# A change to a kernel

A Trainium2 kernel in raw Bass. Each change is traced through the code before it is run; then its result is given, and at the end why.

## The inputs

From the reference program:

~~~python
D_MODEL = 2048
BATCH = 1
SEQ = 256
DEPTH = 1
HEAD_DIM = 128
N_MIX_HEADS = D_MODEL // HEAD_DIM
N_HEADS_A = 4
N_HEADS_B = 6
N_HEADS_C = 6
DILATED_PATTERNS = ((128, 1), (512, 4), (2048, 16))
C_HEADS_PER_PATTERN = N_HEADS_C // len(DILATED_PATTERNS)
OUT_WIDTH = (N_HEADS_A + N_HEADS_B + C_HEADS_PER_PATTERN) * HEAD_DIM
MOBA_BLOCK = 256
MOBA_TOPK = 3
MOBA_Q_CHUNK = 64
SB_Q_BLOCK = 128
ROPE_THETA = 10000.0
MEM_LEN = 256
CROSS_HEADS = 4
CROSS_HEAD_DIM = 128
D_FF = 4 * D_MODEL
RMS_EPS = 1e-6
NEG_INF = -1e30
kernel_name = "hybrid_moba_stickbreak_dilated_block"
_drawn_inputs = setup_inputs
def setup_inputs(seed: int = 0) -> dict:
    key = jax.random.key(seed)
    ks = jax.random.split(key, 17)
    f32 = jnp.float32
    def nrm(k, shape, scale):
        return jax.random.normal(k, shape, f32) * scale
    def gain(k, shape):
        return 1.0 + 0.02 * jax.random.normal(k, shape, f32)
    cw = CROSS_HEADS * CROSS_HEAD_DIM
    return {
        "x": nrm(ks[0], (BATCH, SEQ, D_MODEL), 1.0),
        "mem": nrm(ks[1], (BATCH, MEM_LEN, D_MODEL), 1.0),
        "g_mix": gain(ks[2], (DEPTH, D_MODEL)),
        "w_in": nrm(ks[3], (DEPTH, D_MODEL, 3 * N_MIX_HEADS * HEAD_DIM), D_MODEL ** -0.5),
        "g_out_a": gain(ks[4], (DEPTH, N_HEADS_A * HEAD_DIM)),
        "g_out_b": gain(ks[5], (DEPTH, N_HEADS_B * HEAD_DIM)),
        "g_out_c": gain(ks[6], (DEPTH, C_HEADS_PER_PATTERN * HEAD_DIM)),
        "w_out": nrm(ks[7], (DEPTH, OUT_WIDTH, D_MODEL), OUT_WIDTH ** -0.5),
        "g_cross": gain(ks[8], (DEPTH, D_MODEL)),
        "g_mem": gain(ks[9], (D_MODEL,)),
        "w_cq": nrm(ks[10], (DEPTH, D_MODEL, cw), D_MODEL ** -0.5),
        "w_ckv": nrm(ks[11], (DEPTH, D_MODEL, 2 * cw), D_MODEL ** -0.5),
        "w_co": nrm(ks[12], (DEPTH, cw, D_MODEL), cw ** -0.5),
        "g_mlp": gain(ks[13], (DEPTH, D_MODEL)),
        "w_up": nrm(ks[14], (DEPTH, D_MODEL, D_FF), D_MODEL ** -0.5),
        "w_down": nrm(ks[15], (DEPTH, D_FF, D_MODEL), D_FF ** -0.5),
        "g_final": gain(ks[16], (D_MODEL,)),
    }
def setup_inputs(seed=0):
    import zlib
    import numpy as np
    out = dict(_drawn_inputs(seed))
    spreads = {}
    factors = {'g_out_a': 6.711,
     'g_out_b': 5.355,
     'g_out_c': 8.0,
     'g_cross': 8.0,
     'g_mem': 8.0,
     'g_mlp': 10.331,
     'g_final': 8.506}
    for name, (base, spread) in spreads.items():
        noise = np.random.default_rng([zlib.crc32(name.encode()), seed]).standard_normal(out[name].shape)
        drawn = base * np.exp(spread * noise) if base else spread * noise
        out[name] = __import__('jax').numpy.asarray(drawn.astype(out[name].dtype))
    for name, factor in factors.items():
        out[name] = (out[name] * factor).astype(out[name].dtype)
    return out
~~~

## The kernel

This version passes the check below. Parts that the changes do not touch are left out, as marked.

~~~python
from contextlib import ExitStack
import concourse.bass as bass
import numpy as np
from concourse import mybir
D = 2048
T = 256
P = 128
HEADS_A, HEADS_B, HEADS_C = 4, 6, 6
PATTERNS = ((128, 1), (512, 4), (2048, 16))
HEADS = HEADS_A + HEADS_B + HEADS_C
CROSS = 4
D_FF = 4 * D
# ... lines 13 to 16 left out
KT = D // P
QT = T // P
MIX_C = HEADS_C // len(PATTERNS)
MIX = HEADS_A + HEADS_B + MIX_C
QUARTER = D_FF // 4 // P
CHUNK = KT * P
HALF = CHUNK // 2
CAUSAL = P + T
# ... lines 25 to 34 left out
JOB_CO = JOB_MV + GROUP_V
JOB_MLP = JOB_CO + CROSS
JOBS = JOB_MLP + 4 * 2 * QUARTER
# ... lines 38 to 41 left out
OUT_BC = OUT_MK + CROSS
OUT_OA = OUT_BC + KT
OUT_CQ = OUT_OA + KT
OUT_MV = OUT_CQ + CROSS
OUT_CR = OUT_MV + QT
OUT_CO = OUT_CR + CROSS
# ... lines 48 to 53 stand in the diff
GAINS = G_FINAL + KT
SLOT_B, SLOT_C = 0, 4 * HEADS_A
SLOTS = SLOT_C + 2 * HEADS_C
SLOT_MK, SLOT_MV, SLOT_OA, SLOT_CQ = SLOT_C, SLOT_C + CROSS, SLOT_C + 2 * CROSS, 0
def slot_a(n):
# ... lines 59 to 63 left out
def build(nc, x_in, mem_in, wqk_in, wv_in, wmk_in, wmv_in, wbc_in, woa_in, wcq_in, wco_in,
# ... lines 65 to 67 left out
    with ExitStack() as ctx:
        def sb(name, shape, dt=F32):
            return ctx.enter_context(nc.sbuf_tensor(name, shape, dt))
        def sem(name):
            return ctx.enter_context(nc.semaphore(name))
        x = sb("x", [P, KT, T])
        part_a = sb("part_a", [P, KT, 2, T], F32R)
        part_b = sb("part_b", [P, KT, 2, T], F32R)
# ... lines 76 to 84 stand in the diff
        spare = sb("spare", [P, 2, T])
        acc = sb("acc", [P, T])
        squares = sb("squares", [P, 2, T])
# ... lines 88 to 93 stand in the diff
        score = [flat[:, h * CAUSAL:(h + 1) * CAUSAL] for h in range(2)]
        soft = [flat[:, (2 + h) * CAUSAL:(3 + h) * CAUSAL] for h in range(2)]
        weight = [flat[:, (4 + h) * CAUSAL:(5 + h) * CAUSAL] for h in range(2)]
        scores_c = flat[:, 0:3 * CAUSAL].rearrange("p (g n) -> p g n", g=3)
        weights_c = flat[:, 3 * CAUSAL:6 * CAUSAL].rearrange("p (g n) -> p g n", g=3)
        held = 6 * CAUSAL
# ... lines 100 to 102 left out
        score_a = [values[:, 0, 512 + n * CAUSAL:512 + (n + 1) * CAUSAL] for n in range(2)]
        weight_a = [values[:, 0, 512 + n * CAUSAL:512 + (n + 1) * CAUSAL] for n in range(2, 4)]
        flat_v = values[:, :, :].rearrange("p t n -> p (t n)")
        cross_p = [flat_v[:, h * 512:(h + 1) * 512] for h in range(2)]
        cross_w = [flat_v[:, (2 + h) * 512:(3 + h) * 512] for h in range(4)]
        cross_peak = flat_v[:, 3072:3080]
# ... lines 109 to 114 stand in the diff
            "p (t n) -> p t n", t=QT)
        bank = [ctx.enter_context(nc.psum_tensor(f"bank{n}", [P, 512], F32)) for n in range(BANKS)]
        extra = [ctx.enter_context(nc.psum_tensor(f"extra{n}", [P, 512], F32)) for n in range(4)]
        landed = [sem(f"landed{n}") for n in range(4)]
        high_ready = sem("high_ready")
        low_ready = sem("low_ready")
        half_done = sem("half_done")
        taken = sem("taken")
        first_landed = [sem(f"first_landed{n}") for n in range(4)]
        second_landed, second_ready = sem("second_landed"), sem("second_ready")
        wide_moved, wide_added, x_wide = sem("wide_moved"), sem("wide_added"), sem("x_wide")
        x_landed = [sem(f"x_landed{n}") for n in range(KT // 2)]
# ... lines 127 to 130 left out
        last_square = sem("last_square")
# ... lines 132 to 136 left out
        z_ready, abs_ready, exp_ready, ln_ready, soft_ready, logw_ready, w_ready = (
            sem("z_ready"), sem("abs_ready"), sem("exp_ready"), sem("ln_ready"), sem("soft_ready"),
            sem("logw_ready"), sem("w_ready"))
        masked_c, peak_c, exp_c, inv_c, prob_c, w_c = (
            sem(n) for n in ("masked_c", "peak_c", "exp_c", "inv_c", "prob_c", "w_c"))
        masked_a, peak_a, exp_a, inv_a, prob_a, w_a = (
            sem(n) for n in ("masked_a", "peak_a", "exp_a", "inv_a", "prob_a", "w_a"))
        merged, merged_high, merged_low = sem("merged"), sem("merged_high"), sem("merged_low")
        x1_high, x1_low, x2_high, x2_low = sem("x1_high"), sem("x1_low"), sem("x2_high"), sem("x2_low")
        cross_s, cross_max, cross_neg, cross_exp, cross_inv, cross_prob = (
            sem(n) for n in ("cross_s", "cross_max", "cross_neg", "cross_exp", "cross_inv", "cross_prob"))
        cross_t, cross_wt, cross_o, cross_high = (
            sem(n) for n in ("cross_t", "cross_wt", "cross_o", "cross_high"))
        up_moved, up_added, act_ready, sq_ready, hid_high, hid_low = (
# ... lines 151 to 156 stand in the diff
        def by(i, n=4):
# ... lines 158 to 163 stand in the diff
            def load(src, off, job, cols=CHUNK):
                if job >= 4:
                    sp.wait_ge(low_ready, off(2) + (2 * job - 6))
                sp.dma_start(staged[:, job % 4, 0:cols], src).then_inc(landed[job % 4], 16)
            def stream(src, job, count, cols=CHUNK):
                with sp.Fori(0, count // 4) as i:
                    for s in range(4):
                        load(src[i * 4 + s, :, 0:cols], by(i), job + s, cols)
            def load_cols(job, first, last, signal):
                sp.dma_start(staged[:, job, first:last], wv_in[job, :, first:last]).then_inc(signal, 16)
# ... lines 174 to 184 left out
            with sp.Fori(0, 3) as i:
                for s in range(4):
                    load(wv_in[i * 4 + (4 + s), :, :], by(i), 4 + s)
            stream(wqk_in, JOB_B, 2 * HEADS)
            stream(wmk_in, JOB_MK, CROSS)
            sp.wait_ge(o_ready, 1 + 5)
            sp.dma_start(x[:, :, :], x_in).then_inc(x_again, 16)
            stream(wbc_in, JOB_BC, KT // 2)
            stream(woa_in, JOB_OA, KT // 4)
# ... lines 194 to 205 stand in the diff
            sp.wait_ge(stored, 16 * len(out_tiles))
# ... lines 207 to 213 stand in the diff
        def _(pool):
            def clear(norm):
                if norm:
                    pool.wait_ge(sum_ready, norm)
                nc.gpsimd.memset(acc[:, :], 0.0).then_inc(acc_clear, 1)
                pool.wait_ge(acc_clear, norm + 1)
            def add_square(tile, norm, t, off=0):
# ... lines 221 to 223 left out
                nc.gpsimd.tensor_tensor(squares[:, 0, :], tile, tile, ALU.mult).then_inc(sq_made, 1)
# ... lines 225 to 256 left out
            for t in range(HEADS_A):
                pool.wait_ge(o_taken, 1 + HEADS_B + MIX_C + t + 1)
                add_square(qk[:, SLOT_OA + t, :], N_A, t)
            for t in range(HEADS_B + MIX_C, MIX):
                merge_low(t)
            for norm in (N_X1, N_X2):
# ... lines 263 to 268 stand in the diff
                    pool.wait_ge(taken, i * 4 + (OUT_LAST + s + 1))
                    add_square(x[:, i * 4 + s, :], N_LAST, s, i * 4)
            for t in range(KT - 4, KT - 1):
                pool.wait_ge(taken, OUT_LAST + t + 1)
                add_square(x[:, t, :], N_LAST, t)
        @block.scalar
        def _(act):
            nc.scalar.preload_act_table_set("natural_log_exp_and_others")
            act.dma_start(gains[:, :], gains_in).then_inc(gains_landed, 16)
            def split(off, job, half):
                if half == 0:
                    act.wait_ge(landed[job % 4], off(4) + 16 * (job // 4 + 1))
                if job >= 2:
                    act.wait_ge(half_done, off(2) + (2 * (job - 2) + half + 1))
                cols = slice(half * HALF, (half + 1) * HALF)
                nc.scalar.activation(w_high[:, job % 2, cols], staged[:, job % 4, cols],
                                     ACT.Copy).then_inc(high_ready, 1)
            def split_first(part):
# ... lines 287 to 290 left out
                cols = slice(half * HALF, (half + 1) * HALF)
                nc.scalar.activation(w_high[:, job % 2, cols], staged[:, job, cols],
                                     ACT.Copy).then_inc(high_ready, 1)
            def norm_factor(norm, width, src, slot, cols=T):
                act.wait_ge(sum_ready, norm + 1)
                nc.scalar.activation(factor[:, slot, 0:cols], src[:, 0:cols], ACT.Ln, bias=eps[:, :],
                                     scale=1.0 / width).then_inc(log_ready, 1)
# ... lines 298 to 480 left out
            for s in range(8):
# ... lines 482 to 490 left out
                if s == 7:
                    act.wait_ge(half_done, 2 * JOB_CO)
                    nc.scalar.activation(mem_v[:, 1, :], bank[1][:, :], ACT.Copy,
                                         scale=factor[:, F_MEM, T + 1:T + 2]).then_inc(taken, 1)
                split(none, JOB_CQ + s + 2, 1)
            for h in range(CROSS):
                act.wait_ge(cross_o, h + 1)
# ... lines 498 to 540 stand in the diff
            tt = nc.vector.tensor_tensor
            stt = nc.vector.scalar_tensor_tensor
            def split(off, job, half):
                dve.wait_ge(high_ready, off(2) + (2 * job + half + 1))
                cols = slice(half * HALF, (half + 1) * HALF)
                tt(w_low[:, job % 2, cols], staged[:, job % 4, cols], f32(w_high[:, job % 2, cols]),
                   ALU.subtract).then_inc(low_ready, 1)
            def done(off, job):
                dve.wait_ge(half_done, off(2) + (2 * job + 2))
            def roped(off, slot, n_turn, n_out, job):
                done(off, job)
                src = bank[job % 4]
# ... lines 553 to 557 left out
            def added(off, job, n_wide, dst, fac):
                dve.wait_ge(wide_moved, off(1) + (n_wide + 1))
                at = spare[:, job % 2, :]
# ... lines 561 to 746 left out
            def cross_probs(h):
# ... lines 748 to 751 left out
                for t in range(QT):
                    cols = slice(t * T, (t + 1) * T)
# ... lines 754 to 756 left out
            for s in range(8):
# ... lines 758 to 762 left out
                if s == 7:
                    done(none, JOB_CQ + s)
                    nc.vector.tensor_scalar(mem_v[:, 0, :], bank[0][:, :], factor[:, F_MEM, T:T + 1], None,
                                            ALU.mult).then_inc(taken, 1)
# ... lines 767 to 769 left out
                if 2 <= s < 6:
                    cross_probs(s - 2)
            for h in range(CROSS):
                dve.wait_ge(cross_high, h + 1)
# ... lines 774 to 820 stand in the diff
                tt(x_gained[:, tiles, :], x_gained[:, tiles, :],
                   factor[:, F_LAST:F_LAST + 1, 0:T].to_broadcast([P, tiles.stop - tiles.start, T]),
                   ALU.mult).then_inc(y_ready, 1)
        @block.tensor
        def _(pe):
            mm = nc.tensor.matmul
            def half_job(off, job, half, out, part, tiles, count=8, total=KT, place=0, wide=True,
                         slot=lambda kt: kt, waits={}):
                pe.wait_ge(low_ready, off(2) + (2 * job + half + 1))
                for n in range(count):
                    if n in waits:
                        pe.wait_ge(*waits[n])
                    kt = tiles + n
                    cols = slice(half * HALF + (place + n) * P, half * HALF + (place + n + 1) * P)
                    high, low = w_high[:, job % 2, cols], w_low[:, job % 2, cols]
                    first, last_tile = kt == 0, kt == total - 1
                    if wide:
                        both = part[:, slot(kt), :, :].rearrange("p a n -> p (a n)")
                        if kt % 2 == 0:
                            mm(out[:, :], high, both, start=first, stop=False)
                        last = mm(out[:, 0:T], low, part[:, slot(kt), 0, :], start=False, stop=False)
                        if kt % 2:
                            last = mm(out[:, :], high, both, start=False, stop=last_tile)
                    else:
                        mm(out[:, 0:T], high, part[:, slot(kt), 0, :], start=first, stop=False)
                        mm(out[:, 0:T], high, part[:, slot(kt), 1, :], start=False, stop=False)
                        last = mm(out[:, 0:T], low, part[:, slot(kt), 0, :], start=False, stop=last_tile)
                return last
            def job_of(off, job, n_out, part, ready=None, wide=True, slot=lambda kt: kt):
                pe.wait_ge(taken, off(1) + (n_out + 1))
                for half in range(2):
                    waits = {}
                    if ready is not None:
                        waits = ({0: (ready, 12), 4: (ready, 14), 6: (ready, KT)} if half
                                 else {0: (ready, 8)})
                    half_job(off, job, half, bank[job % 4], part, 8 * half, wide=wide,
                             slot=slot, waits=waits).then_inc(half_done, 1)
# ... lines 858 to 1034 left out
            pe.wait_ge(taken, BANKS + OUT_CR)
            for h in range(CROSS):
                pe.wait_ge(cross_wt, h + 1)
                for k in range(QT):
                    last = mm(bank[h][:, 0:T], mem_v[:, k, h * P:(h + 1) * P],
                              cross_w[h][:, k * T:(k + 1) * T], start=k == 0, stop=k == QT - 1)
# ... lines 1041 to 1072 stand in the diff
            mm(extra[3][:, 0:T], ones, squares[:, 1, :], start=False, stop=True).then_inc(sum_ready, 1)
def shape_constants():
    inverse = (1.0 / (np.float32(THETA) ** (np.arange(0, P, 2, dtype=np.float32) / np.float32(P)))).astype(np.float32)
    angle = (np.arange(T, dtype=np.float32)[:, None] * inverse[None, :]).astype(np.float32).T
    cos, sin = np.cos(angle), np.sin(angle)
    rope = np.stack([np.concatenate([cos, cos]), np.concatenate([-sin, sin])], axis=1)
    query, key = np.arange(T)[:, None], np.arange(T)[None, :]
    def tiles(seen):
        bias = np.where(seen, 0.0, NEG).astype(np.float32)
        return np.concatenate([bias[0:P, 0:P], bias[P:T, :]], axis=1)
# ... lines 1083 to 1087 left out
    masks = np.stack([causal, past] + dilated, axis=1)
    row, col = np.arange(P)[:, None], np.arange(P)[None, :]
# ... lines 1090 to 1092 left out
def laid_out(inputs):
    a = {k: np.asarray(v) for k, v in inputs.items()}
    def tokens(v):
# ... lines 1096 to 1110 left out
    gains = np.concatenate([a["g_mix"][0], a["g_out_b"][0], a["g_out_c"][0], a["g_out_a"][0],
                            a["g_cross"][0], a["g_mem"], a["g_mlp"][0], a["g_final"]]).reshape(GAINS, P).T
    rope, masks, square = shape_constants()
# ... lines 1114 to 1133 left out
~~~

## The check

Each version is built for the chip and then run in the instruction-level simulator with its race detector on. The run must end, and the outputs must be finite and agree with the reference within bounds. A version can fail by a data race, a semaphore race, a deadlock, NaN or inf, wrong values, a read of memory that it has not written, or a refusal by the build. The simulator fills memory that was never written with NaN and refuses most reads of bytes that still belong to an earlier tile.

## Change 1, to the kernel above

~~~diff
--- before.py
+++ after.py
@@ -48,6 +48,12 @@
 OUT_MLP = OUT_CO + KT
 OUT_PIECES = (1, 1, 2, 4, 4, 4)
 WARM_UP = 8
+SUMMED_QUARTERS = 3
+GROUP_HALVES = 20
+GROUP_STEPS = 12
+QUARTER_HALVES = 2 * QUARTER + 2 * GROUP_HALVES
+FREE_STEPS = 8
+H_SUMS, H_B, H_C = 7, 12, 16
 BANKS = 4
 G_MIX, G_OUT, G_CROSS = 0, KT, KT + MIX
 G_MEM, G_MLP, G_FINAL = G_CROSS + KT, G_CROSS + 2 * KT, G_CROSS + 3 * KT
@@ -76,9 +82,7 @@
         staged = sb("staged", [P, 4, CHUNK])
         w_high = sb("w_high", [P, 2, CHUNK], F32R)
         w_low = sb("w_low", [P, 2, CHUNK], F32R)
-        qk = sb("qk", [P, SLOTS, T])
         values = sb("values", [P, QT, HEADS * P])
-        masks = sb("masks", [P, 2 + len(PATTERNS), CAUSAL])
         square = sb("square", [P, 3, P])
         gains = sb("gains", [P, GAINS])
         rope = sb("rope", [P, 2, T])
@@ -88,6 +92,13 @@
         factor = sb("factor", [P, 3, T + QT])
         peak, total = sb("peak", [P, 4]), sb("total", [P, 4])
         eps = sb("eps", [P, 1])
+        with nc.sbuf_tensor("qk", [P, SLOTS, T], F32) as qk, \
+                nc.sbuf_tensor("masks", [P, 2 + len(PATTERNS), CAUSAL], F32) as masks:
+            pass
+        hidden = sb("hidden", [P, 2, T])
+        token_sums = sb("token_sums", [P, 4, P])
+        part_s = sb("part_s", [P, 2, 2, 4 * P], F32R)
+        common = sb("common", [P, 2, 512])
         ident, ones, below = square[:, 0, :], square[:, 1, :], square[:, 2, :]
         MASK_A, MASK_B, MASK_C = 0, 1, 2
         flat = x[:, :, :].rearrange("p t n -> p (t n)")
@@ -109,6 +120,7 @@
         cross_bias = flat_v[:, 3080:3088]
         cross_total = flat_v[:, 3088:3096]
         idle = values[:, 1, 0:T]
+        y = values
         x_gained = values[:, :, :].rearrange("p t n -> p (t n)").rearrange("p (t n) -> p t n", t=KT)
         mem_raw = qk[:, SLOTS - KT:SLOTS, :]
         mem_v = qk[:, SLOT_MV:SLOT_MV + CROSS, :].rearrange("p s n -> p (s n)").rearrange(
@@ -151,6 +163,9 @@
             sem(n) for n in ("up_moved", "up_added", "act_ready", "sq_ready", "hid_high", "hid_low"))
         idle_ready, idle_done = sem("idle_ready"), sem("idle_done")
         x_gain, y_ready, stored = sem("x_gain"), sem("y_ready"), sem("stored")
+        token_made, s_high, s_low = sem("token_made"), sem("s_high"), sem("s_low")
+        weight_made, common_moved, y_step = sem("weight_made"), sem("common_moved"), sem("y_step")
+        y_clear, y_turned, y_added = sem("y_clear"), sem("y_turned"), sem("y_added")
         block = ctx.enter_context(nc.Block())
         def f32(ap):
             return ap.bitcast(F32)
@@ -158,6 +173,21 @@
             return lambda k: i * (n * k)
         def none(k):
             return 0
+        def mlp(q, i=0):
+            return lambda k: q * {1: QUARTER, 2: QUARTER_HALVES, 4: 8 * 16}[k] + i * (4 * k)
+        H_MLP = 2 * JOB_MLP
+        def down_half(q, g):
+            return q * QUARTER_HALVES + (H_MLP + 2 * QUARTER + g * GROUP_HALVES)
+        def half_slot(h):
+            return h % 4 // 2, slice(h % 2 * HALF, (h % 2 + 1) * HALF)
+        def by_kt(slot):
+            return staged[:, slot, :].rearrange("p (o k c) -> p k o c", o=4, k=4)
+        def by_pair(slot, row):
+            return staged[:, slot, :].rearrange("p (o a b c) -> p b a o c", o=4, a=2, b=2)[:, row, :, :, :]
+        def half_4d(buffer, h):
+            slot, cols = half_slot(h)
+            return buffer[:, slot, cols].rearrange("p (k o c) -> p k o c", k=2, o=4)
+        SLOT_S, SLOT_RA, SLOT_RB, SLOT_RC = (0, 2), (2, 0), (2, 0), (0, 2)
         out_tiles = [slice(sum(OUT_PIECES[:n]), sum(OUT_PIECES[:n + 1])) for n in range(len(OUT_PIECES))]
         @block.sync
         def _(sp):
@@ -194,12 +224,30 @@
             stream(wcq_in, JOB_CQ, CROSS)
             stream(wmv_in, JOB_MV, GROUP_V)
             stream(wco_in, JOB_CO, CROSS)
-            with sp.Fori(0, 4) as q:
-                for part, src in enumerate((wup_in, wdown_in)):
-                    with sp.Fori(0, QUARTER // 4) as i:
-                        for s in range(4):
-                            load(src[q * 16 + i * 4 + s, :, :],
-                                 lambda k: q * (32 * k) + i * (4 * k), JOB_MLP + 16 * part + s)
+            def load_up(q):
+                with sp.Fori(0, QUARTER // 4) as i:
+                    for s in range(4):
+                        load(wup_in[q * 16 + i * 4 + s, :, :], mlp(q, i), JOB_MLP + s)
+            def load_unit(q, g, unit, slot, free):
+                for n in range(2):
+                    sp.wait_ge(low_ready, q * QUARTER_HALVES + (H_MLP + free[n]))
+                    sp.dma_start(staged[:, slot + n, :].rearrange("p (o c) -> p o c", o=4),
+                                 wdown_in[bass.ds(q * 16 + (8 * g + 4 * n), 4), :,
+                                          512 * unit:512 * (unit + 1)].rearrange("o p c -> p o c")).then_inc(
+                        landed[slot + n], 16)
+            with sp.Fori(0, SUMMED_QUARTERS) as q:
+                load_up(q)
+                for g in range(2):
+                    at = 2 * QUARTER + g * GROUP_HALVES
+                    last = at - GROUP_HALVES
+                    load_unit(q, g, 0, SLOT_S[g], (last + H_B + 2, last + H_B + 4) if g else (at - 6, at - 4))
+                    load_unit(q, g, 1, SLOT_RA[g], (last + H_C + 2, at) if g else (at - 2, at))
+                    load_unit(q, g, 2, SLOT_RB[g], (at + 5, at + 7))
+                    load_unit(q, g, 3, SLOT_RC[g], (at + H_B, at + H_B))
+            load_up(3)
+            with sp.Fori(0, QUARTER // 4) as i:
+                for s in range(4):
+                    load(wdown_in[i * 4 + (3 * 16 + s), :, :], mlp(3, i), JOB_MLP + 16 + s)
             for n, tiles in enumerate(out_tiles):
                 sp.wait_ge(y_ready, n + 1)
                 sp.dma_start(out[:, tiles, :], x_gained[:, tiles, :]).then_inc(stored, 16)
@@ -207,7 +255,7 @@
         SUMMED = [0]
         for tiles in (KT, KT, HEADS_B, MIX_C, HEADS_A, KT, KT, KT - 1):
             SUMMED.append(SUMMED[-1] + tiles)
-        OUT_LAST = BANKS + OUT_MLP + 3 * 2 * KT + KT
+        OUT_LAST = BANKS + OUT_MLP + 4 * QUARTER
         N_X, N_MEM, N_B, N_C, N_A, N_X1, N_X2, N_LAST = range(8)
         F_X, F_MEM, F_B, F_C, F_A, F_X1, F_X2, F_LAST = 0, 1, 2, 0, 2, 1, 0, 1
         @block.gpsimd
@@ -263,6 +311,8 @@
                 clear(norm)
                 for t in range(KT):
                     add_made(norm, t)
+            pool.wait_ge(cross_o, CROSS)
+            nc.gpsimd.memset(y[:, :, :], 0.0).then_inc(y_clear, 1)
             clear(N_LAST)
             with pool.Fori(0, KT // 4 - 1) as i:
                 for s in range(4):
@@ -498,43 +548,103 @@
                 nc.scalar.activation(part_b[:, h, 0, :], bank[h][:, 0:T], ACT.Copy).then_inc(cross_high, 1)
             grow(JOB_CO, OUT_CO, N_X2, part_a, lambda t: t, G_MLP, x2_high, 1)
             norm_factor(N_X2, D, extra[3], F_X2)
-            def mlp_quarter(q, last):
-                with act.Fori(0, QUARTER // 4) as i:
-                    for s in range(4):
-                        n = q * 16 + i * 4 + s
-                        off = lambda k: q * (32 * k) + i * (4 * k)
-                        split(off, JOB_MLP + s + 2, 0)
-                        act.wait_ge(half_done, off(2) + (2 * (JOB_MLP + s) + 2))
-                        act.wait_ge(hid_low, n + 1)
-                        nc.scalar.activation(spare[:, 1, :], bank[s][:, T:2 * T], ACT.Copy).then_inc(up_moved, 1)
-                        act.wait_ge(act_ready, n + 1)
-                        nc.scalar.activation(spare[:, 1, :], spare[:, 0, :], ACT.Square).then_inc(sq_ready, 1)
-                        act.wait_ge(sq_ready, n + 1)
-                        nc.scalar.activation(part_b[:, i * 4 + s, 0, :], spare[:, 1, :],
-                                             ACT.Copy).then_inc(hid_high, 1)
-                        split(lambda k: q * (32 * k) + i * (4 * k), JOB_MLP + s + 2, 1)
-                def gained(i, s):
-                    act.wait_ge(taken, i * 4 + (OUT_LAST + s + 1))
-                    nc.scalar.activation(x_gained[:, i * 4 + s, :], x[:, i * 4 + s, :], ACT.Copy,
-                                         scale=gains[:, bass.ds(i * 4 + (G_FINAL + s), 1)]).then_inc(x_gain, 1)
-                with act.Fori(0, KT // 4 - last) as i:
-                    for s in range(4):
-                        for half in range(2):
-                            split(lambda k: q * (32 * k) + i * (4 * k), JOB_MLP + QUARTER + s + 2, half)
-                        if last:
-                            gained(i, s)
-                if last:
-                    for s in range(4):
-                        for half in range(2 if s < 2 else 0):
-                            split(none, JOBS - 4 + s + 2, half)
-                        if s == 3:
-                            act.wait_ge(taken, OUT_LAST + KT)
-                            nc.scalar.activation(squares[:, 1, :], x[:, KT - 1, :],
-                                                 ACT.Square).then_inc(last_square, 1)
-                        gained(3, s)
-            with act.Fori(0, 3) as q:
-                mlp_quarter(q, 0)
-            mlp_quarter(3, 1)
+            def up(q, i, s, tokens=False):
+                n = q * 16 + i * 4 + s
+                act.wait_ge(half_done, mlp(q, i)(2) + (2 * (JOB_MLP + s) + 2))
+                act.wait_ge(hid_low, n + 1)
+                nc.scalar.activation(spare[:, 1, :], bank[s][:, T:2 * T], ACT.Copy).then_inc(up_moved, 1)
+                act.wait_ge(act_ready, n + 1)
+                if tokens and s % 2 == 0:
+                    act.wait_ge(token_made, q * 8 + 2 * s)
+                nc.scalar.activation(hidden[:, s % 2, :], spare[:, 0, :], ACT.Square).then_inc(sq_ready, 1)
+                act.wait_ge(sq_ready, n + 1)
+                nc.scalar.activation(part_b[:, i * 4 + s, 0, :], hidden[:, s % 2, :],
+                                     ACT.Copy).then_inc(hid_high, 1)
+            def up_group(q, i, tokens=False):
+                for s in range(4):
+                    split(mlp(q, i), JOB_MLP + s + 2, 0)
+                    up(q, i, s, tokens)
+                    split(mlp(q, i), JOB_MLP + s + 2, 1)
+                    if tokens and s % 2:
+                        act.wait_ge(token_made, q * 8 + 4 * (s // 2 + 1))
+                        nc.scalar.activation(part_s[:, s // 2, 0, :],
+                                             token_sums[:, :, :].rearrange("p n c -> p (n c)"),
+                                             ACT.Copy).then_inc(s_high, 1)
+            def down_high(q, g, h, src):
+                at = down_half(q, g)
+                act.wait_ge(half_done, at + (h - 3))
+                nc.scalar.activation(half_4d(w_high, h), src, ACT.Copy).then_inc(high_ready, 1)
+            def arrived(q, slot, use):
+                for n in range(2):
+                    act.wait_ge(landed[slot + n], q * 128 + 16 * (JOB_MLP // 4 + 4 + use + 1))
+            def s_tiles(q, g, tiles):
+                slot = SLOT_S[g]
+                for h in tiles:
+                    if h == 0:
+                        arrived(q, slot, 2 * g)
+                    down_high(q, g, h, by_pair(slot + (h == 2), h > 0))
+            def s_sums(q, g):
+                slot = SLOT_S[g]
+                for n, (col, row) in enumerate(((0, 0), (1, 0), (1, 1), (0, 1))):
+                    act.wait_ge(weight_made, q * 8 + (4 * g + n + 1))
+                    down_high(q, g, H_SUMS + n, by_pair(slot + col, row))
+                    if n == 0:
+                        act.wait_ge(half_done, down_half(q, g) + 1)
+                        act.wait_ge(y_step, q * (2 * GROUP_STEPS) + (FREE_STEPS + g * GROUP_STEPS - 4))
+                        nc.scalar.activation(common[:, 0, :], bank[0][:, :], ACT.Copy).then_inc(common_moved, 1)
+                act.sem_inc(high_ready, 1)
+            def r_tiles(q, g, first, slot, use, tiles):
+                for n in tiles:
+                    if n % 2 == 0:
+                        act.wait_ge(landed[slot + n // 2], q * 128 + 16 * (JOB_MLP // 4 + 4 + use + 1))
+                    down_high(q, g, first + n, by_kt(slot + n // 2)[:, n % 2 * 2:n % 2 * 2 + 2, :, :])
+            with act.Fori(0, SUMMED_QUARTERS) as q:
+                up_group(q, 0, True)
+                with act.Fori(1, QUARTER // 4 - 1) as i:
+                    up_group(q, i)
+                for s in range(4):
+                    if s < 2:
+                        split(mlp(q, 3), JOB_MLP + s + 2, 0)
+                    else:
+                        s_tiles(q, 0, (2 * s - 4,))
+                    up(q, 3, s)
+                    if s < 2:
+                        split(mlp(q, 3), JOB_MLP + s + 2, 1)
+                    elif s == 2:
+                        s_tiles(q, 0, (1,))
+                    else:
+                        r_tiles(q, 0, 3, SLOT_RA[0], 0, (0,))
+                for g in range(2):
+                    r_tiles(q, g, 3, SLOT_RA[g], 2 * g, (1, 2, 3))
+                    s_sums(q, g)
+                    r_tiles(q, g, H_B, SLOT_RB[g], 1 + g, (0, 1, 2, 3)) if g == 0 else r_tiles(
+                        q, g, H_B, SLOT_RB[g], 3, (0, 1, 2, 3))
+                    r_tiles(q, g, H_C, SLOT_RC[g], 1 + 2 * g, (0, 1, 2, 3))
+                    if g == 0:
+                        s_tiles(q, 1, (0, 1, 2))
+                        r_tiles(q, 1, 3, SLOT_RA[1], 2, (0,))
+                for s in range(2):
+                    for half in range(2):
+                        split(mlp(q + 1), JOB_MLP + s, half)
+            with act.Fori(0, QUARTER // 4) as i:
+                up_group(3, i)
+            def gained(i, s):
+                act.wait_ge(taken, i * 4 + (OUT_LAST + s + 1))
+                nc.scalar.activation(x_gained[:, i * 4 + s, :], x[:, i * 4 + s, :], ACT.Copy,
+                                     scale=gains[:, bass.ds(i * 4 + (G_FINAL + s), 1)]).then_inc(x_gain, 1)
+            with act.Fori(0, KT // 4 - 1) as i:
+                for s in range(4):
+                    for half in range(2):
+                        split(mlp(3, i), JOB_MLP + QUARTER + s + 2, half)
+                    gained(i, s)
+            for s in range(4):
+                for half in range(2 if s < 2 else 0):
+                    split(mlp(3, 3), JOB_MLP + QUARTER + s + 2, half)
+                if s == 3:
+                    act.wait_ge(taken, OUT_LAST + KT)
+                    nc.scalar.activation(squares[:, 1, :], x[:, KT - 1, :],
+                                         ACT.Square).then_inc(last_square, 1)
+                gained(3, s)
             norm_factor(N_LAST, D, extra[3], F_LAST)
         @block.vector
         def _(dve):
@@ -774,47 +884,168 @@
                 tt(part_b[:, h, 1, :], bank[h][:, 0:T], f32(part_b[:, h, 0, :]),
                    ALU.subtract).then_inc(taken, 1)
             grow(JOB_CO, OUT_CO, part_a, lambda t: t, G_MLP, x2_high, x2_low)
-            def mlp_quarter(q, last):
-                with dve.Fori(0, QUARTER // 4) as i:
-                    for s in range(4):
-                        n = q * 16 + i * 4 + s
-                        off = lambda k: q * (32 * k) + i * (4 * k)
-                        split(off, JOB_MLP + s + 2, 0)
-                        dve.wait_ge(up_moved, n + 1)
-                        tt(spare[:, 0, :], spare[:, 1, :], bank[s][:, 0:T], ALU.add).then_inc(up_added, 1)
-                        dve.wait_ge(up_added, n + 1)
-                        stt(spare[:, 0, :], spare[:, 0, :], 0.0, factor[:, F_X2, 0:T],
-                            ALU.max, ALU.mult).then_inc(act_ready, 1)
-                        dve.sem_inc(taken, 1)
-                        dve.wait_ge(hid_high, n + 1)
-                        tt(part_b[:, i * 4 + s, 1, :], spare[:, 1, :], f32(part_b[:, i * 4 + s, 0, :]),
-                           ALU.subtract).then_inc(hid_low, 1)
-                        split(off, JOB_MLP + s + 2, 1)
-                def down(i, s):
-                    n = q * 16 + i * 4 + (KT + s + 1)
-                    off = lambda k: q * (32 * k) + i * (4 * k)
-                    done(off, JOB_MLP + QUARTER + s)
-                    tt(x[:, i * 4 + s, :], x[:, i * 4 + s, :], bank[s][:, 0:T], ALU.add).then_inc(x_wide, 1)
-                    dve.wait_ge(x_wide, n)
-                    tt(x[:, i * 4 + s, :], x[:, i * 4 + s, :], bank[s][:, T:2 * T], ALU.add).then_inc(taken, 1)
-                with dve.Fori(0, KT // 4 - last) as i:
-                    for s in range(4):
-                        off = lambda k: q * (32 * k) + i * (4 * k)
-                        split(off, JOB_MLP + QUARTER + s + 2, 0)
-                        down(i, s)
-                        split(off, JOB_MLP + QUARTER + s + 2, 1)
-                if last:
-                    for s in range(4):
-                        if s < 2:
-                            split(none, JOBS - 4 + s + 2, 0)
-                        down(3, s)
-                        if s < 2:
-                            split(none, JOBS - 4 + s + 2, 1)
+            def up(q, i, s):
+                n = q * 16 + i * 4 + s
+                dve.wait_ge(up_moved, n + 1)
+                tt(spare[:, 0, :], spare[:, 1, :], bank[s][:, 0:T], ALU.add).then_inc(up_added, 1)
+                dve.wait_ge(up_added, n + 1)
+                stt(spare[:, 0, :], spare[:, 0, :], 0.0, factor[:, F_X2, 0:T],
+                    ALU.max, ALU.mult).then_inc(act_ready, 1)
+                dve.sem_inc(taken, 1)
+                dve.wait_ge(hid_high, n + 1)
+                tt(part_b[:, i * 4 + s, 1, :], hidden[:, s % 2, :], f32(part_b[:, i * 4 + s, 0, :]),
+                   ALU.subtract).then_inc(hid_low, 1)
+            def sums_of_tokens(q, s):
+                n = q * 8 + 4 * (s // 2)
+                first, second = ([hidden[:, k, m * P:(m + 1) * P] for k in range(2)] for m in range(2))
+                dve.wait_ge(sq_ready, q * 16 + s + 1)
+                if s // 2:
+                    dve.wait_ge(s_low, q * 2 + s // 2)
+                tt(token_sums[:, 0, :], second[0], second[1], ALU.add).then_inc(token_made, 1)
+                tt(token_sums[:, 2, :], first[0], second[0], ALU.subtract).then_inc(token_made, 1)
+                dve.wait_ge(token_made, n + 1)
+                tt(token_sums[:, 1, :], token_sums[:, 0, :], first[0], ALU.subtract).then_inc(token_made, 1)
+                dve.wait_ge(token_made, n + 3)
+                tt(token_sums[:, 3, :], first[1], token_sums[:, 1, :], ALU.subtract).then_inc(token_made, 1)
+            def up_group(q, i, tokens=False, turned_y=False):
+                for s in range(4):
+                    split(mlp(q, i), JOB_MLP + s + 2, 0)
+                    up(q, i, s)
+                    if tokens and s % 2:
+                        sums_of_tokens(q, s)
+                    if turned_y:
+                        dve.wait_ge(y_turned, i * 4 + (s + 1))
+                        tt(x[:, i * 4 + s, :], x[:, i * 4 + s, :], extra[s][:, 0:T], ALU.add).then_inc(y_added, 1)
+                    split(mlp(q, i), JOB_MLP + s + 2, 1)
+                    if tokens and s % 2:
+                        dve.wait_ge(s_high, q * 2 + s // 2 + 1)
+                        tt(part_s[:, s // 2, 1, :], token_sums[:, :, :].rearrange("p n c -> p (n c)"),
+                           f32(part_s[:, s // 2, 0, :]), ALU.subtract).then_inc(s_low, 1)
+            def down_low(q, g, h, src):
+                dve.wait_ge(high_ready, down_half(q, g) + (h + 1))
+                tt(half_4d(w_low, h), src, f32(half_4d(w_high, h)), ALU.subtract).then_inc(low_ready, 1)
+            def s_tile(q, g, h):
+                down_low(q, g, h, by_pair(SLOT_S[g] + (h == 2), h > 0))
+            def sum_of_weights(q, g, n):
+                slot = SLOT_S[g]
+                b11, b21 = (by_pair(slot, row) for row in range(2))
+                b12, b22 = (by_pair(slot + 1, row) for row in range(2))
+                if n == 2:
+                    dve.wait_ge(weight_made, q * 8 + (4 * g + 1))
+                if n == 3:
+                    dve.wait_ge(weight_made, q * 8 + (4 * g + 3))
+                to, left, right = ((b11, b12, b11), (b12, b22, b12), (b22, b22, b11), (b21, b21, b22))[n]
+                tt(to, left, right, ALU.subtract).then_inc(weight_made, 1)
+            def s_sum(q, g, n):
+                col, row = ((0, 0), (1, 0), (1, 1), (0, 1))[n]
+                down_low(q, g, H_SUMS + n, by_pair(SLOT_S[g] + col, row))
+            def r_tile(q, g, first, slot, n):
+                down_low(q, g, first + n, by_kt(slot + n // 2)[:, n % 2 * 2:n % 2 * 2 + 2, :, :])
+            def step(q, g, n):
+                left, right = (slice((2 * g + col) * 512, (2 * g + col + 1) * 512) for col in range(2))
+                y11, y12, y21, y22 = y[:, 0, left], y[:, 0, right], y[:, 1, left], y[:, 1, right]
+                u, v = common[:, 0, :], common[:, 1, :]
+                to, one, two = ((y11, y11, u), (u, u, bank[2][:, :]), (v, u, bank[3][:, :]),
+                                (u, u, bank[1][:, :]), (y22, y22, bank[1][:, :]), (y21, y21, v),
+                                (y12, y12, u), (y22, y22, v), (y11, y11, extra[0][:, :]),
+                                (y21, y21, extra[2][:, :]), (y12, y12, extra[1][:, :]),
+                                (y22, y22, extra[3][:, :]))[n]
+                made = q * (2 * GROUP_STEPS) + (FREE_STEPS + g * GROUP_STEPS)
+                done_by = {0: 1, 1: H_SUMS + 3, 2: H_SUMS + 2, 3: H_SUMS + 1, 8: H_C + 2, 9: H_C + 2,
+                           10: H_C + 4, 11: H_C + 4}
+                if n == 0:
+                    dve.wait_ge(common_moved, q * 2 + (g + 1))
+                elif n in done_by:
+                    dve.wait_ge(half_done, down_half(q, g) + done_by[n])
+                if n:
+                    dve.wait_ge(y_step, made + n)
+                tt(to, one, two, ALU.add).then_inc(y_step, 1)
+            def down_group(q, g, ahead):
+                ra, rb, rc = SLOT_RA[g], SLOT_RB[g], SLOT_RC[g]
+                sum_of_weights(q, g, 1)
+                r_tile(q, g, 3, ra, 1)
+                sum_of_weights(q, g, 2)
+                r_tile(q, g, 3, ra, 2)
+                sum_of_weights(q, g, 3)
+                r_tile(q, g, 3, ra, 3)
+                for n in range(4):
+                    s_sum(q, g, n)
+                dve.sem_inc(low_ready, 1)
+                r_tile(q, g, H_B, rb, 0)
+                r_tile(q, g, H_B, rb, 1)
+                step(q, g, 0)
+                step(q, g, 1)
+                r_tile(q, g, H_B, rb, 2)
+                step(q, g, 2)
+                step(q, g, 3)
+                r_tile(q, g, H_B, rb, 3)
+                step(q, g, 4)
+                step(q, g, 5)
+                r_tile(q, g, H_C, rc, 0)
+                step(q, g, 6)
+                step(q, g, 7)
+                r_tile(q, g, H_C, rc, 1)
+                r_tile(q, g, H_C, rc, 2)
+                r_tile(q, g, H_C, rc, 3)
+                ahead(0)
+                ahead(1)
+                step(q, g, 8)
+                step(q, g, 9)
+                ahead(2)
+                step(q, g, 10)
+                step(q, g, 11)
+                ahead(3)
+            def next_group(q):
+                def ahead(n):
+                    if n < 3:
+                        s_tile(q, 1, n)
+                    else:
+                        sum_of_weights(q, 1, 0)
+                        r_tile(q, 1, 3, SLOT_RA[1], 0)
+                return ahead
+            def next_quarter(q):
+                return lambda n: split(mlp(q + 1), JOB_MLP + n // 2, n % 2)
             dve.wait_ge(factor_ready, N_X2 + 1)
             dve.wait_ge(taken, BANKS + OUT_MLP)
-            with dve.Fori(0, 3) as q:
-                mlp_quarter(q, 0)
-            mlp_quarter(3, 1)
+            dve.wait_ge(y_clear, 1)
+            dve.sem_inc(y_step, FREE_STEPS)
+            with dve.Fori(0, SUMMED_QUARTERS) as q:
+                up_group(q, 0, True)
+                with dve.Fori(1, QUARTER // 4 - 1) as i:
+                    up_group(q, i)
+                for s in range(4):
+                    if s < 2:
+                        split(mlp(q, 3), JOB_MLP + s + 2, 0)
+                    else:
+                        s_tile(q, 0, 2 * s - 4)
+                    up(q, 3, s)
+                    if s < 2:
+                        split(mlp(q, 3), JOB_MLP + s + 2, 1)
+                    elif s == 2:
+                        s_tile(q, 0, 1)
+                    else:
+                        sum_of_weights(q, 0, 0)
+                        r_tile(q, 0, 3, SLOT_RA[0], 0)
+                down_group(q, 0, next_group(q))
+                down_group(q, 1, next_quarter(q))
+            with dve.Fori(0, QUARTER // 4) as i:
+                up_group(3, i, turned_y=True)
+            def down(i, s):
+                done(mlp(3, i), JOB_MLP + QUARTER + s)
+                tt(x[:, i * 4 + s, :], x[:, i * 4 + s, :], bank[s][:, 0:T], ALU.add).then_inc(x_wide, 1)
+                dve.wait_ge(x_wide, i * 4 + (KT + s + 1))
+                tt(x[:, i * 4 + s, :], x[:, i * 4 + s, :], bank[s][:, T:2 * T], ALU.add).then_inc(taken, 1)
+            with dve.Fori(0, KT // 4 - 1) as i:
+                for s in range(4):
+                    split(mlp(3, i), JOB_MLP + QUARTER + s + 2, 0)
+                    down(i, s)
+                    split(mlp(3, i), JOB_MLP + QUARTER + s + 2, 1)
+            for s in range(4):
+                if s < 2:
+                    split(mlp(3, 3), JOB_MLP + QUARTER + s + 2, 0)
+                down(3, s)
+                if s < 2:
+                    split(mlp(3, 3), JOB_MLP + QUARTER + s + 2, 1)
             dve.wait_ge(factor_ready, N_LAST + 1)
             dve.wait_ge(x_gain, KT)
             for tiles in out_tiles:
@@ -1041,32 +1272,101 @@
                 last.then_inc(cross_o, 1)
             short_jobs(JOB_CO, OUT_CO, part_b, 0,
                        {h: (taken, BANKS + OUT_CR + h + 1) for h in range(CROSS)})
-            def up(off, s, ready=None):
-                job_of(off, JOB_MLP + s, OUT_MLP + s, part_a, ready)
-            def down(q):
-                with pe.Fori(0, KT // 4) as i:
-                    for s in range(4):
-                        off = lambda k: q * (32 * k) + i * (4 * k)
-                        job = JOB_MLP + QUARTER + s
-                        pe.wait_ge(taken, off(1) + (OUT_MLP + QUARTER + s + 1))
-                        for half in range(2):
-                            waits = {} if s else {0: 12, 4: 15, 7: 16} if half else {0: 8}
-                            waits = {n: (hid_low, q * 16 + (1 + tiles)) for n, tiles in waits.items()}
-                            half_job(off, job, half, bank[job % 4], part_b, 8 * half,
-                                     waits=waits).then_inc(half_done, 1)
+            def up(q, i, s, ready=None):
+                job_of(mlp(q, i), JOB_MLP + s, OUT_MLP + s, part_a, ready)
+            def r_half(q, g, first, n, unit):
+                at = down_half(q, g)
+                slot, cols = half_slot(first + n)
+                pe.wait_ge(low_ready, at + (first + n + 1))
+                pe.wait_ge(hid_low, q * 16 + (1 + 4 * unit + n % 2 * 2 + 2))
+                for k in range(2):
+                    kt = 4 * unit + n % 2 * 2 + k
+                    high, low = (w[:, slot, cols][:, k * 512:(k + 1) * 512] for w in (w_high, w_low))
+                    for t in range(QT):
+                        out = extra[2 * t + n // 2]
+                        tokens = slice(t * P, (t + 1) * P)
+                        opens = unit == 1 and n % 2 == 0 and k == 0 and t == 1
+                        ends = unit == 3 and n % 2 == 1 and k == 1
+                        mm(out[:, :], part_b[:, kt, 0, tokens], high, start=opens, stop=False)
+                        mm(out[:, :], part_b[:, kt, 0, tokens], low, start=False, stop=False)
+                        last = mm(out[:, :], part_b[:, kt, 1, tokens], high, start=False, stop=ends)
+                last.then_inc(half_done, 1)
+            def s_half(q, g, h, out, tiles, ends=False, opens=True, done_by=1):
+                pe.wait_ge(low_ready, down_half(q, g) + (h + 1))
+                slot, cols = half_slot(h)
+                for pair in range(2):
+                    high, low = (w[:, slot, cols][:, pair * 512:(pair + 1) * 512] for w in (w_high, w_low))
+                    a_high, a_low = tiles(pair)
+                    mm(out[:, :], a_high, high, start=opens and pair == 0, stop=False)
+                    mm(out[:, :], a_high, low, start=False, stop=False)
+                    last = mm(out[:, :], a_low, high, start=False, stop=ends and pair == 1)
+                last.then_inc(half_done, done_by)
+            def block_of(k, t):
+                return lambda pair: [part_b[:, 2 * pair + k, a, t * P:(t + 1) * P] for a in range(2)]
+            def sum_of(n):
+                return lambda pair: [part_s[:, pair, a, n * P:(n + 1) * P] for a in range(2)]
+            def down_group(q, g):
+                steps = q * (2 * GROUP_STEPS) + (FREE_STEPS + g * GROUP_STEPS)
+                if g == 0:
+                    pe.wait_ge(taken, mlp(q)(1) + (BANKS + OUT_MLP + 13))
+                pe.wait_ge(hid_low, q * 16 + (1 + 4))
+                pe.wait_ge(y_step, steps - 4)
+                s_half(q, g, 0, bank[0], block_of(0, 0), ends=True)
+                pe.wait_ge(y_step, steps - 3)
+                s_half(q, g, 1, extra[0], block_of(1, 0))
+                pe.wait_ge(y_step, steps - 1)
+                pe.wait_ge(s_low, q * 2 + 2)
+                s_half(q, g, 2, extra[1], sum_of(3))
+                pe.wait_ge(y_step, steps)
+                for n in range(4):
+                    r_half(q, g, 3, n, 1)
+                if g == 0:
+                    pe.wait_ge(taken, mlp(q)(1) + (BANKS + OUT_MLP + 16))
+                s_half(q, g, H_SUMS, bank[1], sum_of(0), ends=True)
+                s_half(q, g, H_SUMS + 1, bank[3], sum_of(2), ends=True)
+                s_half(q, g, H_SUMS + 2, bank[2], sum_of(1), ends=True)
+                s_half(q, g, H_SUMS + 3, extra[2], block_of(1, 1), opens=False, done_by=2)
+                for n in range(4):
+                    r_half(q, g, H_B, n, 2)
+                for n in range(4):
+                    r_half(q, g, H_C, n, 3)
             for s in range(4):
-                up(none, s, x2_low if s == 0 else None)
+                up(0, 0, s, x2_low if s == 0 else None)
                 if s == 0:
                     norm_sum(N_X2, extra[3])
             with pe.Fori(1, QUARTER // 4) as i:
                 for s in range(4):
-                    up(by(i), s)
-            down(0)
-            with pe.Fori(1, 4) as q:
+                    up(0, i, s)
+            for g in range(2):
+                down_group(0, g)
+            with pe.Fori(1, SUMMED_QUARTERS) as q:
+                pe.wait_ge(y_step, q * (2 * GROUP_STEPS) + (FREE_STEPS - 4))
                 with pe.Fori(0, QUARTER // 4) as i:
                     for s in range(4):
-                        up(lambda k: q * (32 * k) + i * (4 * k), s)
-                down(q)
+                        up(q, i, s)
+                for g in range(2):
+                    down_group(q, g)
+            pe.wait_ge(y_step, SUMMED_QUARTERS * 2 * GROUP_STEPS + FREE_STEPS - 4)
+            for n in range(KT):
+                up(3, n // 4, n % 4)
+                if n == 0:
+                    pe.wait_ge(y_step, SUMMED_QUARTERS * 2 * GROUP_STEPS + FREE_STEPS)
+                if n >= 4:
+                    pe.wait_ge(y_added, n - 3)
+                for t in range(QT):
+                    last = nc.tensor.transpose(extra[n % 4][:, t * P:(t + 1) * P],
+                                               y[:, t, n * P:(n + 1) * P], ident)
+                last.then_inc(y_turned, 1)
+            with pe.Fori(0, KT // 4) as i:
+                for s in range(4):
+                    off = mlp(3, i)
+                    job = JOB_MLP + QUARTER + s
+                    pe.wait_ge(taken, off(1) + (OUT_MLP + QUARTER + s + 1))
+                    for half in range(2):
+                        waits = {} if s else {0: 12, 4: 15, 7: 16} if half else {0: 8}
+                        waits = {n: (hid_low, 3 * 16 + (1 + tiles)) for n, tiles in waits.items()}
+                        half_job(off, job, half, bank[job % 4], part_b, 8 * half,
+                                 waits=waits).then_inc(half_done, 1)
             pe.wait_ge(acc_made, SUMMED[N_LAST + 1])
             mm(extra[3][:, 0:T], ones, acc[:, :], start=True, stop=False)
             pe.wait_ge(last_square, 1)
~~~

### Trace

1. The diff, hunk by hunk.
 - Constants: 20 halves per group and 72 per quarter (32 + 40). `FREE_STEPS = 8`; `H_SUMS, H_B, H_C = 7, 12, 16`.
 - Memory: `qk` and `masks` are allocated last and released at once. `hidden`, `token_sums`, `part_s` and `common` follow over the same bytes, and `y = values`.
 - Nine semaphores and the helpers `mlp`, `down_half`, `by_kt`, `by_pair`, `half_4d` are added.
 - Sync: `load_unit` replaces the down loads of quarters 0 to 2.
 - Pool: `OUT_LAST` changes and a memset of `y` is added.
 - ACT: `down_high`, `s_sums`, `r_tiles`, and a bare `act.sem_inc(high_ready, 1)`.
 - DVE: token sums, weight sums, `step`, and a bare `dve.sem_inc(low_ready, 1)`.
 - PE: `s_half`, `r_half`, transposes of `y` into `extra`, and `done_by=2`.

2. Memory. `qk` is 28 slots of 1 KiB and `masks` 7.5 KiB, 35.5 KiB in all. The overlay takes 2 + 2 + 8 + 4 = 16 KiB, which falls inside it, so the peak does not grow. If `hidden` starts where `qk` did, the overlay covers slots 0 to 15, while `mem_v` is in slots 20 to 23. The first write to `hidden` follows `half_done` of an MLP job, which PE issues after all its cross-attention reads. How the builder treats a handle used after its release is not printed.

3. Does the memset of `y` hit live data? It waits `pool.wait_ge(cross_o, CROSS)`, and `cross_o` is attached to the last matmul reading `cross_w`. DVE waits `y_clear` before the first step. Later `gained` rewrites `values` after `taken`, which follows `y_added` and the transposes. Closed.

4. The algebra. Token sums are S1 = A21+A22, S2 = S1−A11, S3 = A11−A21, S4 = A12−S2. The weight sums in place are b11 = B12−B11, b12 = B22−B12, b22 = B22−b11, b21 = B21−b22. Products: bank0 = A11·B11, bank1 = S1·b11, bank2 = S2·b22, bank3 = S3·b12, extra0 = A12·B21, extra1 = S4·B22, extra2 += A22·b21. Steps 0 to 11 give Y22 = P1+P6+P7+P5 and the other three Winograd outputs. `opens` starts extra2 and extra3 at unit 1, t = 1; `s_half` starts extra0 and extra1. The values are right if the reads are ordered.

5. Loads. Group 0, at = 32: unit 0 waits 26 and 28, the ends of up jobs 12 and 13 in slots 0 and 1. Unit 1 waits 30 and 32; unit 2 waits 37 and 39, after halves 3–4 and 5–6; unit 3 waits 44. Group 1, at = 52, last = 32: 46 and 48, 50 and 52, 57 and 59, 64. The next quarter's slot 0 waits 72 − 6, which is half 13 of group 1, the last reader of slot 0. Each slot gets 4 + 4 loads, 128 per quarter, and the `use` numbers 0, 0, 1, 1, 2, 2, 3, 3 match. Closed.

6. Banks and `y_step`. For group g, `steps - 4` is the previous group's step 7, so banks 0 to 3 are read out. `steps - 3` frees extra0, `steps - 1` frees extra1, and `steps` frees all. The first group starts at 8, from `dve.sem_inc(y_step, FREE_STEPS)` with no earlier `y_step` increment in flight. Step 1 waits 10 halves for bank2 (h 9), step 2 waits 9 for bank3, step 3 waits 8 for bank1; steps 8 to 11 wait 18 and 20. `taken` +13 covers bank0 and +16 the rest. No bank conflict here.

7. Deadlock? Group 1's h 0 in ACT waits `half_done` 17 of group 0, and PE has all low halves of group 0 by then. Step 8 waits 18, `ahead(2)` 19, step 10 waits 20. h 6 waits PE's h 2, which needs step 10; it is issued before DVE's `r_tile` 3. In quarter 3, DVE's turn n waits transpose n, which PE issues after up job n; that job's halves were split in turn n − 2. `y_added, n - 3` for n = 4 is 1. No cycle.

8. Hidden and token buffers. `hidden[s % 2]` is rewritten after `hid_low` n + 1 and, in the token group, for even s also after `token_made` 8q + 2s. The sums of s = 3 wait `s_low` 2q + 1. PE waits `s_low` 2q + 2 before h 2. Closed.

9. The skipped half 11. PE covers it with `last.then_inc(half_done, done_by)`, where 2 is attached to the matmul itself. On ACT the end of `s_sums` is instead `down_high(q, g, H_SUMS + n, ...)` with n = 3, an activation with `.then_inc(high_ready, 1)`, followed at once by `act.sem_inc(high_ready, 1)`. Can the bare increment land first? The Trainium skill's PSUM page states that semaphore operations run on the sequencer, which waits only for earlier engine instructions to be dispatched, and that such an increment is not a completion signal.

10. In numbers, q = 0, g = 0, base b = down_half: halves 0 to 9 give b + 10. Half 10 is in flight on ACT and the bare increment makes b + 11. DVE's `s_sum` 3 waits `high_ready, down_half(q, g) + (h + 1)` with h = 10, which is b + 11. So the wait can be met by either increment, and DVE may read `w_high` slot 1, first half, while ACT still writes it. No wait stands between the activation and the increment.

11. DVE repeats it: `s_sum(q, g, 3)` increments `low_ready` on completion, then `dve.sem_inc(low_ready, 1)` follows with no wait. PE's `s_half(q, g, H_SUMS + 3, ...)` waits b + 11 on `low_ready` and would read half 10 of `w_low` and `w_high`. Is this like the older `dve.sem_inc(taken, 1)`? There `dve.wait_ge(up_added, n + 1)` stands before it, and the loop is preceded by `dve.wait_ge(taken, BANKS + OUT_MLP)`. No `taken` increment is in flight at that point. The new places lack such a wait.

12. Remaining places. The count of `x_wide` (KT + s + 1) and `OUT_LAST` = BANKS + OUT_MLP + 64 agree with 64 ups. The transposes are fp32 into fp32 PSUM, 128 × 128. `down` of q = 3 reads `x` written under `y_added`; PE observed 12 of them, and the later tiles rest on a later DVE split that PE waited for. Each step takes at most one PSUM input.

13. Weighing. Algebra, loads, banks and progress close. What stays open is the pair of bare increments after an unfinished increment on the same semaphore, first met on `high_ready` in group 0 of quarter 0. If the increment in fact follows the engine's completion, the version passes. By the stated sequencer behaviour the wait for half 10 has two possible increments, so the forecast is a semaphore race, with passing a close second.

Verdict before the run: it fails with a semaphore race (chance of passing: 42 in 100).

### Result

The version failed with a semaphore race.

~~~text
SemaphoreRace: Activation (I-2317) increments semaphore 104:high_ready from 195 to 196 and is not ordered after DVE (I-4246)'s wait for it >= 192, which can be met by Activation (I-2290) (incremented it to 192) and also by this update: on hardware the wait may pass after either.
~~~

## Trying a fix

Steps 9 to 11 found it. I-2317 is likely the bare `act.sem_inc(high_ready, 1)`, 195 to 196; with base 184 likely, DVE's wait for 192 is half 7's, earlier than step 10 picked. Half 10's own instruction must carry both counts, on `low_ready` too.

~~~diff
--- before.py
+++ after.py
@@ -574,5 +574,6 @@
                 at = down_half(q, g)
                 act.wait_ge(half_done, at + (h - 3))
-                nc.scalar.activation(half_4d(w_high, h), src, ACT.Copy).then_inc(high_ready, 1)
+                nc.scalar.activation(half_4d(w_high, h), src, ACT.Copy).then_inc(
+                    high_ready, 2 if h == H_SUMS + 3 else 1)
             def arrived(q, slot, use):
                 for n in range(2):
@@ -593,5 +594,4 @@
                         act.wait_ge(y_step, q * (2 * GROUP_STEPS) + (FREE_STEPS + g * GROUP_STEPS - 4))
                         nc.scalar.activation(common[:, 0, :], bank[0][:, :], ACT.Copy).then_inc(common_moved, 1)
-                act.sem_inc(high_ready, 1)
             def r_tiles(q, g, first, slot, use, tiles):
                 for n in tiles:
@@ -924,5 +924,6 @@
             def down_low(q, g, h, src):
                 dve.wait_ge(high_ready, down_half(q, g) + (h + 1))
-                tt(half_4d(w_low, h), src, f32(half_4d(w_high, h)), ALU.subtract).then_inc(low_ready, 1)
+                tt(half_4d(w_low, h), src, f32(half_4d(w_high, h)), ALU.subtract).then_inc(
+                    low_ready, 2 if h == H_SUMS + 3 else 1)
             def s_tile(q, g, h):
                 down_low(q, g, h, by_pair(SLOT_S[g] + (h == 2), h > 0))
@@ -971,5 +972,4 @@
                 for n in range(4):
                     s_sum(q, g, n)
-                dve.sem_inc(low_ready, 1)
                 r_tile(q, g, H_B, rb, 0)
                 r_tile(q, g, H_B, rb, 1)
~~~

Both counts of half 10 now come from its own activation and subtraction, which finish after the earlier halves of the same engine, so no uncounted increment can run ahead. Totals stay at 20 per group, and the step from 10 to 12 meets the wait for 11, as `done_by=2` does on PE. An increment of 2 on these engines, and a fault hidden later in the overlay or the new steps, remain the risks. Chance of passing: 77 in 100.

The patched version passed the check.

The run confirms that the build and the check accept an increment of 2 on both engines. The patch cures the fault and gives up no part of the change; no wait was added. "Half 10's own instruction must carry both counts" is too strong: a wait for that copy's count before the bare increment would also order it. The base of 184 leans on left-out job counts. The `low_ready` hunk was not tested alone, and the patched version was not run on a chip.

## Why change 1 failed

An increment that a wait did not count is safe if ordered after that wait or after the increments it counted; the bare ones on `high_ready` and `low_ready`, by the PSUM page of step 9, had neither. Before the change, in the printed lines, no half was skipped: each count came on its copy or subtract, finishing in engine order. On a chip, DVE could subtract `w_high` before ACT had written it, by that page (not run).

The trace in hindsight. The forecast was right. Steps 9 and 10 decided it: "Can the bare increment land first?" The loads of step 5, at 26 to 64, and the b + 11 for half 10 agree with a recount.

The message names an earlier wait than step 10 did, with the same bare increment. The result settles step 13's doubt whether the bare increment follows the engine's completion: the check does not credit that. Step 11's second place, `dve.sem_inc(low_ready, 1)`, is gone from the patched version, but no message named it. The older `dve.sem_inc(taken, 1)` stays in the patched version and passes, protected as step 11 says. Steps 2 and 12 leaned in part on unseen builder behaviour and on the left-out `grow`.

To carry over. When a change adds a bare `sem_inc` on a semaphore that engine instructions also increment, check for each wait on it that does not count the bare increment that this increment is ordered after that wait or after the increments that the wait counts; otherwise add such an order, or put the extra count on the engine instruction.
